# A change to a kernel

A Trainium2 kernel in raw Bass. Each change is traced through the code before it is run; then its result is given, and at the end why.

## The inputs

From the reference program:

~~~python
D_MODEL = 1024
BATCH = 1
SEQ = 128
DEPTH = 2
DEC_BATCH = 1
DEC_SEQ = 512
PAST_LEN = 128
GRID_W = 64
N_EVEN = (DEPTH + 1) // 2
N_ODD = DEPTH // 2
ADA_CHUNKS = 6
EPS = 1e-6
HY_WIDTH = D_MODEL // 2
HY_ORDER = 2
HY_BANDS = 16
HY_EMB = 1 + 2 * HY_BANDS
HY_FFN = 64
S5_WIDTH = D_MODEL // 2
S5_CH = 16
S5_GROUPS = S5_WIDTH // S5_CH
S5_P = 64
ML_WIDTH = D_MODEL
ML_HEADS = 8
ML_DH = ML_WIDTH // ML_HEADS
ML_CHUNK = 128
PK_HEADS = 8
PK_DQ = 256
PK_HALF = PK_DQ // 2
N_KEYS = 128
N_EXPERTS = N_KEYS * N_KEYS
PK_TOPK = 16
PEER_BLOCK = 128
kernel_name = 'hyena_s5_mlstm_peer_diffusion_step'
~~~

The reference program's inputs, by name, type and shape:

~~~text
x_prompt: float32 [1, 128, 1024]
x_sample: float32 [1, 512, 1024]
state_s5_re: float32 [1, 1, 2, 32, 64]
state_s5_im: float32 [1, 1, 2, 32, 64]
state_mlstm_C: float32 [1, 1, 2, 8, 128, 128]
state_mlstm_n: float32 [1, 1, 2, 8, 128]
state_mlstm_m: float32 [1, 1, 2, 8]
c: float32 [1, 1024]
c_ctx: float32 [1024]
norm_g: float32 [2, 2, 1024]
ada_w: float32 [2, 1024, 6144]
ada_b: float32 [2, 6144]
final_g: float32 [1024]
ev_w_in: float32 [1, 1024, 2048]
hy_conv_w: float32 [1, 3, 1536]
hy_conv_b: float32 [1, 1536]
hy_w1: float32 [1, 33, 64]
hy_b1: float32 [1, 64]
hy_w2: float32 [1, 64, 64]
hy_b2: float32 [1, 64]
hy_w3: float32 [1, 64, 2048]
hy_freq: float32 [1, 64]
hy_decay: float32 [1, 2048]
hy_bias: float32 [1, 2, 512]
s5_a_re: float32 [1, 2, 32, 64]
s5_a_im: float32 [1, 2, 32, 64]
s5_b_re: float32 [1, 2, 32, 64, 16]
s5_b_im: float32 [1, 2, 32, 64, 16]
s5_c_re: float32 [1, 2, 32, 16, 64]
s5_c_im: float32 [1, 2, 32, 16, 64]
s5_log_step: float32 [1, 2, 32]
s5_d: float32 [1, 512]
s5_glu_w: float32 [1, 512, 512]
s5_glu_b: float32 [1, 512]
ev_w_out: float32 [1, 1024, 1024]
od_w_in: float32 [1, 1024, 4128]
od_gate_b: float32 [1, 4, 8]
ml_conv_w: float32 [1, 3, 2048]
ml_conv_b: float32 [1, 2048]
ml_norm_g: float32 [1, 1024]
od_w_out: float32 [1, 1024, 1024]
pk_w_q: float32 [2, 1024, 2048]
pk_keys: float32 [2, 8, 2, 128, 128]
pk_u: float32 [2, 16384, 1024]
pk_v: float32 [2, 16384, 1024]
~~~

## The kernel

This version passes the check below. Parts that the changes do not touch are left out, as marked.

~~~python
import math
from contextlib import ExitStack, contextmanager
import numpy as np
import concourse.bass as bass
from concourse import mybir
F32 = mybir.dt.float32
U32 = mybir.dt.uint32
I32 = mybir.dt.int32
ALU = mybir.AluOpType
ACT = mybir.ActivationFunctionType
AX = mybir.AxisListType
P = 128
D = 1024
KD = D // P
CTX = 128
LAT = 512
TOK = CTX + LAT
NT = TOK // P
GROUPS = ((0, CTX), (CTX, TOK))
EPS = 1e-6
HALF = 512
EVEN = TOK // 2
TWO_PI = 2.0 * math.pi
PI_BELOW = 3.1415925
ROUND = 1.5 * 2.0 ** 23
def group_of(tile):
    return 0 if tile == 0 else 1
# ... lines 28 to 32 left out
        self.eng, self.sem, self.n, self.at = eng, sem, 0, 0
    def then(self, ins, mark=None):
        self.count(ins)
        self.settle(mark)
    def count(self, ins):
        self.n += 1
        ins.then_inc(self.sem, 1)
        return self.n
    def settle(self, mark=None, upto=None):
        if mark is None:
            self.eng.wait_ge(self.sem, self.at + (upto or self.n))
        else:
            wait_apart(self.eng, self.sem, self.at + self.n, mark)
    @contextmanager
    def loop(self, start, stop, per):
        before, was = self.n, self.at
# ... lines 49 to 53 left out
        self.at, self.n = was + before + (stop - start) * per, 0
# ... lines 55 to 59 left out
def stage(nc, *names):
    sems = [nc.alloc_semaphore(numbered(n)) for n in names]
    with ExitStack() as ctx:
        yield ctx, sems
    nc.clear_and_free_semaphores(sems)
    nc.all_engine_barrier()
# ... lines 66 to 71 left out
def buf(ctx, nc, name, shape, dt=F32):
    return ctx.enter_context(nc.sbuf_tensor(numbered(name), shape, dt))
MOD = 2 * 6 * D
MOD_FIRST = 2 * D
# ... lines 76 to 78 left out
    at = (6 * layer + chunk) * D
# ... lines 80 to 87 left out
ORDER = DENSE_TILES + ROW_TILES
LAST = ROW_TILES + DENSE_TILES
LAST_ROWS = 118
ND, NR = len(DENSE_TILES), len(ROW_TILES)
# ... lines 92 to 96 left out
BLOCKS = 6
# ... lines 98 to 135 left out
def experts(nc, T, ps, X, mod, gates, ident, layer, shared, HT, H, blk, first_blocks, out):
    names = [f"row_in{b}" for b in range(RING)]
    blocks = [f"block_in{b}" for b in range(BLOCKS)]
    with stage(nc, "next_in", "x_final", "squared", "ms_ready", "rooted", "h_ready",
# ... lines 140 to 159 left out
        cols = buf(ctx, nc, "picked_T", [P, ND, 3, P])
# ... lines 161 to 177 left out
        HTR = shared[:, 2 * D:4 * D].rearrange("p (k t) -> p k t", k=KD)
# ... lines 179 to 185 left out
        gain, scale, shift = rows[:, 5, :], rows[:, 6:8, :], rows[:, 8:10, :]
# ... lines 187 to 199 left out
        def hot(hots, n, count=1):
# ... lines 201 to 509 left out
        def _(dve):
# ... lines 511 to 673 left out
            def add_sums(z):
# ... lines 675 to 679 left out
                dve.sem_inc(x_final, 1)
            def normalize(j):
                t = LAST[j]
                g = group_of(t)
                dve.wait_ge(squared, j + 1)
                line.then(dve.tensor_scalar(ms[:, j:j + 1], ms[:, j:j + 1], 1.0 / D, EPS,
                                            ALU.mult, ALU.add))
                dve.reciprocal(ms[:, j:j + 1], ms[:, j:j + 1]).then_inc(ms_ready, 1)
                dve.wait_ge(rooted, j + 1)
# ... lines 689 to 713 left out
            for c in range(P):
# ... lines 715 to 719 left out
                if c == LAST_ROWS + 4:
                    for _ in taken:
                        pass
                    dve.wait_ge(next_in, 16 + 64 * (1 - layer))
# ... lines 724 to 735 left out
HYW = 512
HYF = 64
EMB = 33
HALVES = LAT // (2 * P)
DFT = P + 2 * HALVES * HALVES * P
def latent_block(m, e, src, dst):
    at = P + (2 * e + src) * HALVES * P + dst * P
    return m[:, at:at + P]
def tokens_of(t):
    if t == 0:
        return slice(0, P)
    e, k = divmod(t - 1, HALVES)
    first = CTX + 2 * P * k + e
# ... lines 749 to 765 stand in the diff
        cond = buf(ctx, nc, "cond", [P, KD, 2])
        z = buf(ctx, nc, "features", [EMB, TOK])
        w1 = buf(ctx, nc, "hy_w1", [EMB, HYF])
        w2 = buf(ctx, nc, "hy_w2", [HYF, HYF])
        w3 = buf(ctx, nc, "hy_w3", [HYF, 4 * HYW])
# ... lines 771 to 778 stand in the diff
        AB = buf(ctx, nc, "taps", [P, 2, NT, 2, HYW])
        ones = buf(ctx, nc, "ones", [P, P])
        bias = buf(ctx, nc, "mod_bias", [1, MOD_FIRST])
        cf = buf(ctx, nc, "cos_fwd", [P, DFT])
# ... lines 783 to 795 stand in the diff
        gain = tmp[:, :, :].rearrange("p o c -> p (o c)")
# ... lines 797 to 806 stand in the diff
            sp.dma_start(pos, T["pos"]).then_inc(x_in, 16)
            sp.dma_start(cf[:], T["cos_fwd"]).then_inc(dft_in, 16)
            sp.dma_start(sf[:], T["sin_fwd"]).then_inc(dft_in, 16)
            sp.wait_ge(rows_added, 4 * blocks)
# ... lines 811 to 817 stand in the diff
                    sp.dma_start(dst[g], mod_row(mod, 0, g, c)).then_inc(norm_in, 16)
        @block.gpsimd
        def _(pool):
            pool.memset(ident[:], 0.0).then_inc(ident_set, 1)
            pool.dma_start(cond[:], T["cond"]).then_inc(cond_in, 16)
            pool.dma_start(bias[:], T["ada_b"][:, 0:MOD_FIRST]).then_inc(bias_in, 16)
            pool.wait_ge(ident_set, 1)
# ... lines 825 to 847 stand in the diff
                        pe.matmul(ps[32 * j:32 * j + 2, at:at + quarter], cond_s[:, k, :],
                                  w[b % 2][:, col:col + quarter], start=(k == 0), stop=False)
                for j in range(4):
                    col = b * HALF + quarter * j
# ... lines 852 to 884 stand in the diff
                    pe.wait_ge(ctx_out, n - 1)
# ... lines 886 to 893 stand in the diff
                if n < 2:
                    pe.wait_ge(ctx_out, n + 3)
                else:
                    pe.wait_ge(dft_out, n - 1)
                for e in range(2):
                    at = (2 * (n % 2) + e) * HALF
                    for k in range(HALVES):
                        mm = pe.matmul(ps[:, at:at + HALF], latent_block((cf, sf)[way], e, k, a),
# ... lines 902 to 943 stand in the diff
                    act.wait_ge(dft_out, n - 1)
# ... lines 945 to 999 stand in the diff
                at = 2 * (n % 2) * HALF
                K = (KC, KS)[way]
                even, odd = ps[:, at:at + HALF], odd_part[:, n % 2, :]
                line.count(dve.tensor_tensor(K[:, 1 + 2 * a, o, :], even, odd, ALU.add))
                line.count(dve.tensor_tensor(K[:, 2 + 2 * a, o, :], even, odd, ALU.subtract))
                line.settle()
                dve.sem_inc(dft_out, 1)
            def first_norm(t):
                g = group_of(t)
                line.then(dve.scalar_tensor_tensor(out=H[:, t, :], in0=X[:, t, :],
# ... lines 1010 to 1063 stand in the diff
        for a, b in GROUPS:
            n = b - a - 1
            ins = dve.scalar_tensor_tensor(
# ... lines 1067 to 1073 stand in the diff
            ctx, (w_in0, w_in1, used, x_out, x_used, taps_in, conv_done, turned, vg_out,
                  dve_line, par_in, phi_set, sines_done, rows_turned, ht_out)):
        w_in = (w_in0, w_in1)
        UP = US[:, :, :].rearrange("p m (i c) -> p m i c", c=CHUNKS)
        w = spare[:, 0:2 * KD * P].rearrange("p (b n) -> p b n", b=2)
        taps = buf(ctx, nc, "conv_taps", [P, hyena, 4])
        cur = buf(ctx, nc, "conv_taps_cur", [P, 4])
        x = buf(ctx, nc, "conv_source", [P, 2, TOK])
        y = buf(ctx, nc, "conv_block", [P, 2, TOK])
        n, at = 2 * PAIRS, 2 * KD * P
# ... lines 1084 to 1090 left out
        def _(sp):
# ... lines 1092 to 1095 left out
            sp.dma_start(taps[:], T["hy_taps"]).then_inc(taps_in, 16)
            for dst, src in ((s.par, "s5_par"), (s.B, "s5_B"), (s.C, "s5_C"), (s.d32, "s5_d")):
                sp.dma_start(dst[:], T[src]).then_inc(par_in, 16)
# ... lines 1099 to 1102 left out
            for dst, src in zip(mats, ("cos_fwd", "sin_fwd", "cos_inv", "sin_inv")):
                sp.dma_start(dst[:], T[src]).then_inc(mats_in, 16)
            sp.dma_start(bias[:], T["hy_bias"].partition_broadcast(P)).then_inc(mats_in, 16)
        @block.tensor
        def _(pe):
# ... lines 1108 to 1119 left out
            def turn(i, b):
                pe.wait_ge(vg_out, 2 * i + (b + 1))
                pe.wait_ge(conv_done, 2 * i + (b + 1))
                for t in range(NT):
                    at = (4 + 2 * b) * HALF + t * P
                    mm = pe.transpose(ps[:, at:at + P], y[:, b, tokens_of(t)], ident[:])
                mm.then_inc(turned, 1)
            for n in range(2 * NT):
                t, q = n // 2, n % 2
# ... lines 1129 to 1135 stand in the diff
            pe.wait_ge(ht_out, 2 * NT)
            for b in range(2):
                products(0, b)
            with pe.Fori(1, hyena // 2) as i:
                for b in range(2):
                    products(i, b)
                    turn(i - 1, b)
            for b in range(2):
                products(hyena // 2, b)
                turn(hyena // 2 - 1, b)
# ... lines 1146 to 1148 left out
        def _(act):
            def drain(i, b, OUT, n):
                act.wait_ge(used, 2 * i + (b + 1))
                for c in range(2):
                    at = (2 * b + c) * HALF
                    ins = act.activation(OUT[:, n, c * EVEN:(c + 1) * EVEN], ps[:, at:at + EVEN],
                                         ACT.Copy)
                ins.then_inc(x_out, 1)
            def place(i, b):
                act.wait_ge(turned, 2 * i + (b + 3))
                act.activation(VG[:, :, bass.ds(i * (2 * P) + b * P, P)],
                               ps[:, (4 + 2 * b) * HALF:(4 + 2 * b) * HALF + TOK]
                               .rearrange("p (t c) -> p t c", c=P), ACT.Copy).then_inc(vg_out, 1)
# ... lines 1162 to 1168 stand in the diff
            for b in range(2):
                drain(0, b, x, b)
            act.sem_inc(vg_out, 2)
            with act.Fori(1, hyena // 2) as i:
                for b in range(2):
                    act.wait_ge(x_used, 2 * i + (b - 1))
                    drain(i, b, x, b)
                    place(i - 1, b)
            def drain_chunks(i, b, m):
                act.wait_ge(used, 2 * i + (b + 1))
                src = ps[:, 2 * b * HALF:2 * (b + 1) * HALF].rearrange(
# ... lines 1180 to 1190 left out
            act.activation(phi[7][:], phi[0][:], ACT.Sin, scale=6.283185).then_inc(sines_done, 1)
            act.activation(phi[8][:], phi[0][:], ACT.Abs).then_inc(sines_done, 1)
            act.wait_ge(sines_done, 2)
            act.activation(phi[8][:], phi[8][:], ACT.Sin, bias=s.quarter[:], scale=-6.283185
                           ).then_inc(sines_done, 1)
            for b in range(2):
                drain_chunks(hyena // 2 + 1, b, 2 + b)
# ... lines 1198 to 1203 stand in the diff
            with line.loop(0, hyena // 2, 8) as i:
                for b in range(2):
                    line.then(dve.tensor_copy(cur[:, :].unsqueeze(1),
                                              taps[:, bass.ds(i * 2 + b, 1), :]))
                    dve.wait_ge(x_out, i * 2 + (b + 1))
                    dve.wait_ge(turned, i * 2 + (b + 1))
                    short_conv(dve, line, y[:, b, :], x[:, b, :], lambda k: cur[:, k:k + 1])
                    dve.sem_inc(conv_done, 1)
                    dve.sem_inc(x_used, 1)
            s5_parameters(line, dve, s, phi, par_in, phi_set, sines_done)
def hyena_convolve(nc, ps, VG, KC, KS, MIXT, ident, mats, bias, mats_in):
    with stage(nc, "angles", "ctx_angles", "mixed", "ctx_mixed", "lines", "z_ready", "turned",
# ... lines 1216 to 1230 left out
        def _(pe):
            pe.wait_ge(mats_in, 80)
# ... lines 1233 to 1340 left out
CHUNKS = TOK // T4
# ... lines 1342 to 1363 left out
class S5Parameters:
    def __init__(self, ctx, nc):
        n = 2 * PAIRS
        def buf(ctx, nc, name, shape):
            return ctx.enter_context(nc.sbuf_tensor(numbered(name), shape, F32, side="right"))
        self.par = buf(ctx, nc, "s5_par", [P, 5, n])
        self.B = buf(ctx, nc, "s5_B", [P, 2, n, S5C])
# ... lines 1371 to 1378 left out
        self.quarter = buf(ctx, nc, "quarter_turn", [P, 1])
def s5_parameters(line, dve, s, phi, par_in, phi_set, sines_done):
    one, tt, ts = line.then, dve.tensor_tensor, dve.tensor_scalar
    n = 2 * PAIRS
    dt, r, lr, li, fr, fi, w1, w2 = phi[1:9]
    whole, pw, tmp = phi[9:12]
    phi = phi[0]
    par, B, C = s.par, s.B, s.C
# ... lines 1387 to 1447 left out
def s5(nc, T, ps, US, before, MIXT, room, ident, s, out_re, out_im, cond_s, mod, glu_w, glu_b, glu_in):
    with stage(nc, "steps_in", "dve_line", "act_line", "pool_line", "cleared", "b_set", "diag_set", "c_set", "a_set", "angle_set", "table_set", "t_raw",
# ... lines 1450 to 1457 left out
        ada_in, mod_out = (ada_in0, ada_in1), (mod_out0, mod_out1)
# ... lines 1459 to 1461 left out
        ones = buf(ctx, nc, "one_one", [1, 2])
# ... lines 1463 to 1465 left out
        par, B, C, negC, hl, r4, kept, pb, pc, quarter = (
# ... lines 1467 to 1475 left out
        A = buf(ctx, nc, "s5_decay", [P, 8, CHUNKS])
# ... lines 1477 to 1533 left out
        def _(pool):
# ... lines 1535 to 1542 left out
            def angles(m):
                s = steps[:, :].unsqueeze(1).to_broadcast(wide)
                both, hi, lo = (hl[:, c, quad(m)].unsqueeze(2).to_broadcast(wide)
# ... lines 1546 to 1924 left out
def project_and_norm(nc, T, ps, MIXT, w, w_in, X, mod, layer, shared, HT, H, blk, first_blocks, ident,
                     room):
    with stage(nc, "g_in", "rows_in", "mm_done", "bank_free", "x_line", "dve_line", "x_ready",
# ... lines 1928 to 1930 left out
        g_row, gain, scale, shift = room[0:2], room[2], room[3:5], room[5:7]
        junk, ring, tmp = room[7], room[8:10], room[10]
        ms = buf(ctx, nc, "mean_square", [P, NT])
        root = buf(ctx, nc, "root", [P, NT])
        HTR = shared[:, 2 * D:4 * D].rearrange("p (k t) -> p k t", k=KD)
# ... lines 1936 to 2032 left out
MLH = 8
# ... lines 2034 to 2036 left out
    R = 2 * TOK
    blocks = 2 * MLH
# ... lines 2039 to 2048 left out
        taps = buf(ctx, nc, "conv_taps", [P, blocks, 4])
        cur = buf(ctx, nc, "conv_taps_cur", [P, 4])
        src = buf(ctx, nc, "conv_source", [P, TOK])
# ... lines 2052 to 2056 left out
        raw = flat4[:, 0:4 * TOK].rearrange("h (j s) -> h j s", j=4)
# ... lines 2058 to 2281 left out
def mlstm_cells(nc, T, ps, QK, KT, VX, HM, negM, COLS, KEEP, ident, out_C, out_n, w_at, w_out_in):
    with stage(nc, "cn_in", "v_ones", "mask_line", "mask_done", "keys_turned", "keys_out", "pair_set",
# ... lines 2284 to 2292 left out
        mask = buf(ctx, nc, "mask", [P, 2, P])
# ... lines 2294 to 2425 left out
        def _(dve):
# ... lines 2427 to 2445 left out
            for n, (p, i) in enumerate(steps):
# ... lines 2447 to 2484 left out
                for d, t in enumerate(tiles(i)):
                    out = HM[:, t, heads(p), :]
                    row = found[:, d, :, 0:P]
# ... lines 2488 to 2490 left out
                    else:
                        if i:
                            one(tt(row, row, by, ALU.mult))
                        else:
                            row = nd[:, d, :, 0:P]
# ... lines 2496 to 2500 left out
def finish_and_project(nc, T, ps, HM, O, MIXT, w_at, w_in, X, mod, shared, HT, H, blk, first_blocks,
                       ident, w_room, rows):
    layer = 1
    with stage(nc, "norm_in", "g_in", "rows_in", "late_in", "head_ms", "head_root", "mixed", "turned",
# ... lines 2505 to 2515 left out
        HTR = shared[:, 2 * D:4 * D].rearrange("p (k t) -> p k t", k=KD)
        first, second, third = ORDER[0:3]
        tmp, g_latent = rows
        norm_row, squares = H[:, 0, :], H[:, 1, :].rearrange("p (h v) -> p h v", v=P)
# ... lines 2520 to 2523 left out
        scale = (O[:, third, :], w_room[0])
# ... lines 2525 to 2546 left out
        def _(pe):
            def turn(name):
                s, i = TURNS.index(name), int(name[1])
                if name[0] == "F":
                    pe.wait_ge(mixed, i + 1)
                    src = heads_of(ORDER[i])
                else:
                    pe.wait_ge(h_ready, i + 1)
                    src = h_of(i)
# ... lines 2556 to 2589 left out
        def _(act):
# ... lines 2591 to 2593 left out
            def turned_out(name):
                s, i = TURNS.index(name), int(name[1])
                t = ORDER[i]
                if name[0] == "F":
                    out, col = MIXT, t
                else:
                    out, col = (HT, i) if i < ND else (HTR, i - ND)
# ... lines 2601 to 2626 left out
        def _(dve):
# ... lines 2628 to 2646 left out
            for i, t in enumerate(ORDER):
# ... lines 2648 to 2650 left out
                for c in range(2):
# ... lines 2652 to 2654 left out
                    col = slice(c * HALF, (c + 1) * HALF)
# ... lines 2656 to 2658 left out
                    tt(X[:, t, col], X[:, t, col], tmp[:, col], ALU.add).then_inc(x_line, 1)
                dve.wait_ge(x_line, 2 * i + 2)
                dve.sem_inc(x_ready, 1)
# ... lines 2662 to 2665 left out
                dve.wait_ge(squared, i + 1)
                one(dve.tensor_scalar(ms[:, i:i + 1], ms[:, i:i + 1], 1.0 / D, EPS, ALU.mult,
                                      ALU.add))
                dve.reciprocal(ms[:, i:i + 1], ms[:, i:i + 1]).then_inc(ms_ready, 1)
                dve.wait_ge(rooted, i + 1)
# ... lines 2671 to 2679 left out
def trunk(nc, T, O):
# ... lines 2681 to 2683 left out
    with ExitStack() as ctx:
        ps = ctx.enter_context(nc.psum_tensor("banks", [P, 8 * HALF], F32))
        X = buf(ctx, nc, "X", [P, NT, D])
        ident = buf(ctx, nc, "ident", [P, P])
        cond_s = buf(ctx, nc, "cond_s", [P, KD, 2])
        def right(c, name, shape):
            return c.enter_context(nc.sbuf_tensor(numbered(name), shape, F32, side="right"))
# ... lines 2691 to 2693 left out
        mats_in, w_in0, w_in1, first0, first1, glu_in = ctx.enter_context(
            carried(nc, "mats_in", "w_out_in", "w_out_in", "first_blocks", "first_blocks", "glu_in"))
        kept, held = ctx.enter_context(ExitStack()), ctx.enter_context(ExitStack())
        with ExitStack() as c1:
            scans = c1.enter_context(ExitStack())
            MIXT = buf(c1, nc, "MIXT", [P, KD, TOK])
            US = buf(c1, nc, "US", [P, 4, TOK])
            with ExitStack() as c0:
                KC = buf(c0, nc, "KC", [P, NT, 2, HYW])
                KS = buf(c0, nc, "KS", [P, NT, 2, HYW])
                H = MIXT[:, :, :].rearrange("p k t -> p (k t)").rearrange("p (t d) -> p t d", d=D)
                start(nc, T, ps, X, ident, cond_s, mod, KC, KS,
                      MIXT[:, :, :].rearrange("p k t -> p (k t)"),
                      US[:, :, :].rearrange("p a t -> p (a t)"), H)
                VG = buf(c0, nc, "VG", [P, NT, 3 * HYW])
                mats = [buf(c0, nc, n, [P, DFT]) for n in ("cos_fwd", "sin_fwd", "cos_inv", "sin_inv")]
                bias = buf(c0, nc, "hy_bias", [P, 2, HYW])
# ... lines 2711 to 2717 stand in the diff
            room = buf(c1, nc, "norm_rows", [P, 11, D])
            glu_b = buf(c1, nc, "glu_b", [P, 4])
            glu_w = room[:, 0:2, :].rearrange("p a d -> p (a d)").rearrange("p (k n) -> p k n", k=4)
            s5(nc, T, ps, US, before_chunks, MIXT, room, ident, par, O["s5_re"], O["s5_im"], cond_s,
               mod, glu_w, glu_b[:], glu_in)
            scans.close()
            shared = right(kept, "shared", [P, 3 * 2 * D])
            HT, H, blk = front(held)
# ... lines 2726 to 2731 left out
        with ExitStack() as c1:
# ... lines 2733 to 2738 left out
            HT = shared[:, 0:KD * TOK].rearrange("p (k t) -> p k t", k=KD)
# ... lines 2740 to 2742 left out
            with ExitStack() as c2:
# ... lines 2744 to 2752 left out
                MIXT = VX[:, :, :, :].rearrange("p t h v -> p (t h v)")[:, 0:KD * TOK].rearrange(
                    "p (k t) -> p k t", k=KD)
                shared = right(kept, "shared", [P, 3 * 2 * D])
                HT, H, blk = front(held)
# ... lines 2757 to 2764 left out
def host_arrays(inp):
# ... lines 2766 to 2777 left out
    quarter = D // 4
# ... lines 2779 to 2785 left out
    feats, times = [], np.ones((2, NT, P), f)
    order = np.concatenate([np.arange(TOK)[tokens_of(t)] for t in range(NT)])
    for g, n in ((0, CTX), (1, LAT)):
# ... lines 2789 to 2792 left out
        own = t[order[CTX:] - CTX] if g else t
        times[0, g:g + 1 + 3 * g] = -own.reshape(-1, P)
        times[1, g, 0] = 0.0
        w = (2 * np.arange(n)[None] + 1) * np.arange(n)[:, None] % (4 * n) * (math.pi / (2 * n))
        parts = [w[e::2, 0:n // 2] for e in range(2)] if g else [w]
        for name, fn in (("cos", np.cos), ("sin", np.sin)):
            for way in ("fwd", "inv"):
                blocks = [fn(v) if way == "fwd" else fn(v).T / n for v in parts]
# ... lines 2801 to 2808 left out
    def taps(w, b):
        return np.concatenate([w, b[None]]).reshape(4, -1, P).transpose(2, 1, 0)
# ... lines 2811 to 2843 left out
def kernel(**inputs):
# ... lines 2845 to 2849 left out
    T = {n[3:-5]: nc.dram_tensor(n, a.shape, mybir.dt.from_np(a.dtype), kind="ExternalInput").ap()
         for n, a in arrays.items()}
    O = {n: nc.dram_tensor(f"out_{n}_dram", shape, F32, kind="ExternalOutput").ap()
# ... lines 2853 to 2858 left out
~~~

## The check

Each version is built for the chip and then run in the instruction-level simulator with its race detector on. The run must end, and the outputs must be finite and agree with the reference within bounds. A version can fail by a data race, a semaphore race, a deadlock, NaN or inf, wrong values, a read of memory that it has not written, or a refusal by the build. The simulator fills memory that was never written with NaN and refuses most reads of bytes that still belong to an earlier tile.

## Change 1, to the kernel above

~~~diff
--- before.py
+++ after.py
@@ -749,17 +749,17 @@
     return slice(first, first + 2 * P - 1, 2)
 def start(nc, T, ps, X, ident, cond_s, mod, KC, KS, spare, spare_rows, H):
     blocks = MOD_FIRST // HALF
-    with stage(nc, "cond_in", "small_in", "decay_in", "ada_in0", "ada_in1", "x_in", "bias_in",
-               "dft_in", "ident_set", "cond_ready", "ada_used", "rows_added", "mod_out", "x_ready",
-               "layer_done", "args_ready", "sines_done", "taps_raw", "env_done", "taps_done",
-               "ab_ready", "sq_done", "sums_done", "rooted", "sqrt_done", "dft_done", "dft_out",
-               "dve_line", "act_line", "ones_set", "norm_in", "squared", "ms_ready", "row_root",
-               "ctx_out", "norm_set", "norm_spread", "odd_out") as (
-            ctx, (cond_in, small_in, decay_in, ada_in0, ada_in1, x_in, bias_in, dft_in, ident_set,
-                  cond_ready, ada_used, rows_added, mod_out, x_ready, layer_done, args_ready,
-                  sines_done, taps_raw, env_done, taps_done, ab_ready, sq_done, sums_done, rooted,
-                  sqrt_done, dft_done, dft_out, dve_line, act_line, ones_set, norm_in, squared,
-                  ms_ready, row_root, ctx_out, norm_set, norm_spread, odd_out)):
+    with stage(nc, "cond_in", "first_in", "small_in", "decay_in", "ada_in0", "ada_in1", "x_in",
+               "bias_in", "dft_in", "ident_set", "cond_ready", "ada_used", "rows_added", "mod_out",
+               "x_ready", "layer_done", "args_ready", "sines_done", "taps_raw", "env_done",
+               "taps_done", "ab_ready", "sq_done", "sums_done", "rooted", "sqrt_done", "dft_done",
+               "dft_out", "dve_line", "act_line", "ones_set", "norm_in", "squared", "ms_ready",
+               "row_root", "ctx_out", "norm_set", "odd_out") as (
+            ctx, (cond_in, first_in, small_in, decay_in, ada_in0, ada_in1, x_in, bias_in, dft_in,
+                  ident_set, cond_ready, ada_used, rows_added, mod_out, x_ready, layer_done,
+                  args_ready, sines_done, taps_raw, env_done, taps_done, ab_ready, sq_done,
+                  sums_done, rooted, sqrt_done, dft_done, dft_out, dve_line, act_line, ones_set,
+                  norm_in, squared, ms_ready, row_root, ctx_out, norm_set, odd_out)):
         ada_in = (ada_in0, ada_in1)
         ms = buf(ctx, nc, "mean_square", [P, NT])
         row_scale = buf(ctx, nc, "root", [P, NT])
@@ -771,8 +771,8 @@
         col = buf(ctx, nc, "hy_cols", [HYF, 3])
         times = buf(ctx, nc, "hy_times", [P, 2, NT])
         decay = buf(ctx, nc, "decay", [P, 4 * HYW])
-        arg = buf(ctx, nc, "sine_arg", [HYF, TOK])
-        turn = buf(ctx, nc, "sine_turn", [HYF, TOK])
+        arg = buf(ctx, nc, "sine_arg", [HYF, 2, EVEN])
+        turn = buf(ctx, nc, "sine_turn", [HYF, 2, EVEN])
         h = buf(ctx, nc, "sine", [HYF, TOK])
         env = buf(ctx, nc, "envelope", [P, 4 * HYW])
         tmp = buf(ctx, nc, "bwd_taps", [P, 2, HYW])
@@ -783,13 +783,12 @@
         sf = buf(ctx, nc, "sin_fwd", [P, DFT])
         block = ctx.enter_context(nc.Block())
         A, B = AB[:, 0], AB[:, 1]
-        four = ps[:, 0:4 * HALF]
         sq = env
         rows = buf(ctx, nc, "mod_rows", [2, MOD_FIRST])
-        one_at = buf(ctx, nc, "one_column", [P, 31])
+        one_at = buf(ctx, nc, "one_column", [P, 63])
         odd_part = buf(ctx, nc, "odd_part", [P, 2, HYW])
-        norm16 = buf(ctx, nc, "norm_rows16", [16, P])
-        own_norm = env[0:16, :].rearrange("p (j c) -> p j c", c=P)
+        norm = buf(ctx, nc, "norm_rows", [P, P])
+        own_norm = env[:, :].rearrange("p (j c) -> p j c", c=P)
         pos = spare[:, 0:(NT - 1) * D].rearrange("p (t d) -> p t d", d=D)
         w = [K[:, :, :, :].rearrange("p t o c -> p (t o c)")[:, 0:KD * HALF] for K in (KC, KS)]
         junk = spare[:, (NT - 1) * D:NT * D]
@@ -797,10 +796,15 @@
         scale = [spare_rows[:, g * D:(g + 1) * D] for g in range(2)]
         shift = [decay[:, g * D:(g + 1) * D] for g in range(2)]
         quarter = HALF // 4
+        SUMS = 4 * HALF
+        def raw_at(u):
+            return u % 3 * 2 * HALF
+        def rows_at(b):
+            return (6 + b % 2) * HALF + b // 2 * quarter
         @block.sync
         def _(sp):
-            for dst, src in ((z, "hy_z"), (w1, "hy_w1"), (w2, "hy_w2"), (col, "hy_cols"),
-                             (w3, "hy_w3"), (times, "hy_times")):
+            sp.dma_start(z[:], T["hy_z"]).then_inc(first_in, 16)
+            for dst, src in ((w2, "hy_w2"), (w3, "hy_w3"), (times, "hy_times")):
                 sp.dma_start(dst[:], T[src]).then_inc(small_in, 16)
             sp.dma_start(decay[:], T["hy_decay"].partition_broadcast(P)).then_inc(decay_in, 16)
             sp.dma_start(X[:], T["x"]).then_inc(x_in, 16)
@@ -811,7 +815,7 @@
             sp.dma_start(mod[:, 0:MOD_FIRST], rows[:]).then_inc(mod_out, 16)
             sp.wait_ge(ab_ready, NT)
             sp.dma_start(gain, T["norm_g"][0, 0].partition_broadcast(P)).then_inc(norm_in, 16)
-            sp.wait_ge(env_done, NT)
+            sp.wait_ge(env_done, 2 * NT)
             sp.wait_ge(mod_out, 16)
             for g in range(2):
                 for dst, c in ((scale, 1), (shift, 0)):
@@ -825,23 +829,34 @@
             pool.affine_select(out=ident[:], in_=ident[:], compare_op=ALU.not_equal, fill=1.0,
                                base=0, pattern=[[-1, P]], channel_multiplier=1
                                ).then_inc(ident_set, 1)
-            pool.wait_ge(small_in, 6 * 16)
+            pool.wait_ge(small_in, 3 * 16)
             for b in range(blocks):
                 if b >= 2:
                     pool.wait_ge(ada_used, b - 1)
                 pool.dma_start(w[b % 2], T["ada_first"][b]).then_inc(ada_in[b % 2], 16)
             pool.wait_ge(ident_set, 2)
-            pool.wait_ge(x_in, 32)
-            pool.tensor_tensor(X[:, 1:NT, :], X[:, 1:NT, :], pos, ALU.add).then_inc(x_ready, 1)
         @block.tensor
         def _(pe):
-            def sine_layer(wl, src):
-                pe.matmul(ps[0:HYF, 0:HALF], wl[:], src[:, 0:HALF], start=True, stop=True)
-                pe.matmul(ps[0:HYF, HALF:TOK], wl[:], src[:, HALF:TOK],
-                          start=True, stop=True).then_inc(layer_done, 1)
+            def sine_layer(wl, src, layer, half):
+                if layer:
+                    pe.wait_ge(sines_done, half + 1)
+                cols = slice(half * EVEN, (half + 1) * EVEN)
+                pe.matmul(ps[0:HYF, (2 * layer + half) * HALF:(2 * layer + half) * HALF + EVEN], wl[:],
+                          src[:, cols], start=True, stop=True).then_inc(layer_done, 1)
+            def raw(u):
+                t, o = divmod(u, 2)
+                if u >= 3:
+                    pe.wait_ge(taps_done, u - 2)
+                for d in range(2):
+                    j, at = 2 * o + d, raw_at(u) + d * HALF
+                    mm = pe.matmul(ps[:, at:at + HALF], h[:, t * P:(t + 1) * P],
+                                   w3[:, j * HYW:(j + 1) * HYW], start=True, stop=True)
+                mm.then_inc(taps_raw, 1)
             def modulation(b):
                 pe.wait_ge(ada_in[b % 2], 16 * (b // 2 + 1))
-                at = (4 + b) * HALF
+                if b >= 2:
+                    pe.wait_ge(rows_added, 4 * (b - 1))
+                at = rows_at(b)
                 for k in range(KD):
                     for j in range(4):
                         col = k * HALF + quarter * j
@@ -852,33 +867,40 @@
                     mm = pe.matmul(ps[32 * j:32 * j + 2, at:at + quarter], ones[0:1, 0:2],
                                    bias[:, col:col + quarter], start=False, stop=True)
                 mm.then_inc(ada_used, 1)
-            pe.wait_ge(small_in, 6 * 16)
-            sine_layer(w1, z)
-            pe.wait_ge(sines_done, 1)
-            sine_layer(w2, h)
+            def sums(t):
+                pe.wait_ge(sq_done, t + 1)
+                for n in range(2 * KD):
+                    q, row = n % 4, 2 * group_of(t) + n % KD // 4
+                    mm = pe.matmul(ps[32 * q:32 * q + 32, SUMS:SUMS + P],
+                                   one_at[:, 31 - row:63 - row], sq[:, n * P:(n + 1) * P],
+                                   start=(t == 0 and n < 4), stop=(t == NT - 1 and n >= 2 * KD - 4))
+                mm.then_inc(sums_done, 1)
+            pe.wait_ge(first_in, 3 * 16)
+            for half in range(2):
+                sine_layer(w1, z, 0, half)
+            pe.wait_ge(small_in, 3 * 16)
+            for half in range(2):
+                sine_layer(w2, h, 1, half)
             pe.wait_ge(cond_ready, 1)
             pe.wait_ge(ones_set, 1)
             pe.wait_ge(bias_in, 16)
-            pe.wait_ge(sines_done, 2)
-            for t in range(NT):
-                if t:
-                    pe.wait_ge(taps_done, t)
-                for j in range(4):
-                    mm = pe.matmul(ps[:, j * HALF:(j + 1) * HALF], h[:, t * P:(t + 1) * P],
-                                   w3[:, j * HYW:(j + 1) * HYW], start=True, stop=True)
-                mm.then_inc(taps_raw, 1)
-                if t < blocks:
-                    modulation(t)
+            pe.wait_ge(args_ready, 3)
+            pe.wait_ge(sines_done, 3)
+            raw(0)
+            pe.wait_ge(args_ready, 4)
+            raw(1)
+            pe.wait_ge(sines_done, 4)
+            raw(2)
+            modulation(0)
+            raw(3)
+            raw(4)
+            modulation(1)
+            for u in range(5, 2 * NT):
+                raw(u)
+            modulation(2)
+            modulation(3)
             pe.wait_ge(dft_in, 32)
-            pe.wait_ge(taps_done, NT)
-            def sums(t):
-                pe.wait_ge(sq_done, t + 1)
-                for n in range(2 * KD):
-                    row = KD * group_of(t) + n % KD
-                    mm = pe.matmul(ps[0:16, 4 * HALF:4 * HALF + P], one_at[:, 15 - row:31 - row],
-                                   sq[:, n * P:(n + 1) * P], start=(t == 0 and n == 0),
-                                   stop=(t == NT - 1 and n == 2 * KD - 1))
-                mm.then_inc(sums_done, 1)
+            pe.wait_ge(taps_done, 2 * NT)
             pe.wait_ge(ab_ready, 1)
             for n in range(4):
                 if n >= 2:
@@ -886,8 +908,6 @@
                 at = 2 * (n % 2) * HALF
                 pe.matmul(ps[:, at:at + HALF], (cf, sf)[n // 2][:, 0:P], AB[:, n // 2, 0, n % 2, :],
                           start=True, stop=True).then_inc(dft_done, 1)
-            pe.wait_ge(rows_added, 4 * blocks)
-            sums(0)
             pe.wait_ge(ab_ready, NT)
             for n in range(8):
                 a, way, o = n // 4, n // 2 % 2, n % 2
@@ -902,42 +922,43 @@
                                        AB[:, way, 1 + HALVES * e + k, o, :],
                                        start=(k == 0), stop=(k == HALVES - 1))
                 mm.then_inc(dft_done, 1)
-                if n + 1 < NT:
-                    sums(n + 1)
+                if n < NT:
+                    sums(n)
+            pe.wait_ge(rows_added, 4 * blocks)
             pe.wait_ge(norm_set, 1)
             for b in range(4):
-                mm = pe.matmul(ps[:, (4 + b) * HALF:(5 + b) * HALF], ones[0:16, :],
-                               env[0:16, b * HALF:(b + 1) * HALF], start=True, stop=True)
-            mm.then_inc(norm_spread, 1)
+                pe.matmul(ps[:, (4 + b) * HALF:(5 + b) * HALF], ones[:],
+                          env[:, b * HALF:(b + 1) * HALF], start=True, stop=True)
         @block.scalar
         def _(act):
             line = Line(act, act_line)
-            act.wait_ge(cond_in, 16)
-            act.activation(cond_s[:], cond[:], ACT.Silu).then_inc(cond_ready, 1)
-            act.wait_ge(decay_in, 16)
-            line.then(act.activation(decay[:], decay[:], ACT.Abs))
-            for layer in range(2):
-                act.wait_ge(args_ready, layer + 1)
-                act.activation(h[:], arg[:], ACT.Sin).then_inc(sines_done, 1)
-            act.wait_ge(small_in, 6 * 16)
-            for t in range(NT):
-                if t:
-                    act.wait_ge(taps_done, t)
-                act.activation(env[:], decay[:], ACT.Exp,
-                               scale=times[:, 0, t:t + 1]).then_inc(env_done, 1)
-            for b in range(blocks):
+            act.dma_start(w1[:], T["hy_w1"]).then_inc(first_in, 16)
+            act.dma_start(col[:], T["hy_cols"]).then_inc(first_in, 16)
+            def mod_copy(b):
                 act.wait_ge(ada_used, b + 1)
-                at = (4 + b) * HALF
+                at = rows_at(b)
                 for k in range(4):
                     col = b * HALF + quarter * k
                     act.activation(rows[:, col:col + quarter],
                                    ps[32 * k:32 * k + 2, at:at + quarter], ACT.Copy
                                    ).then_inc(rows_added, 1)
-            for n in range(4):
-                act.wait_ge(dft_done, n + 1)
-                at = 2 * (n % 2) * HALF
-                act.activation((KC, KS)[n // 2][:, 0, n % 2, :], ps[:, at:at + HALF], ACT.Copy
-                               ).then_inc(ctx_out, 1)
+            def envelope(u):
+                t, o = divmod(u, 2)
+                if u >= 2:
+                    act.wait_ge(taps_done, u - 1)
+                act.activation(env[:, o * 2 * HYW:(o + 1) * 2 * HYW],
+                               decay[:, o * 2 * HYW:(o + 1) * 2 * HYW], ACT.Exp,
+                               scale=times[:, 0, t:t + 1]).then_inc(env_done, 1)
+            def squares(t):
+                act.wait_ge(ab_ready, t + 1)
+                if t:
+                    act.wait_ge(sums_done, t)
+                for n, v in enumerate((A, B)):
+                    ins = act.activation(sq[:, n * 2 * HYW:(n + 1) * 2 * HYW],
+                                         v[:, t].rearrange("p o c -> p (o c)"), ACT.Square)
+                    line.count(ins)
+                line.settle()
+                act.sem_inc(sq_done, 1)
             def odd_copy(n):
                 act.wait_ge(dft_done, 4 + n + 1)
                 if n >= 2:
@@ -945,55 +966,84 @@
                 at = (2 * (n % 2) + 1) * HALF
                 act.activation(odd_part[:, n % 2, :], ps[:, at:at + HALF], ACT.Copy
                                ).then_inc(odd_out, 1)
+            act.wait_ge(cond_in, 16)
+            act.activation(cond_s[:], cond[:], ACT.Silu).then_inc(cond_ready, 1)
             for n in range(4):
-                odd_copy(n)
-            act.wait_ge(x_ready, 1)
+                act.wait_ge(args_ready, n + 1)
+                act.activation(h[:, n % 2 * EVEN:(n % 2 + 1) * EVEN], arg[:, n % 2, :], ACT.Sin
+                               ).then_inc(sines_done, 1)
+                if n == 1:
+                    act.wait_ge(decay_in, 16)
+                    line.then(act.activation(decay[:], decay[:], ACT.Abs))
+            act.wait_ge(small_in, 3 * 16)
+            for u in range(2 * NT):
+                envelope(u)
+                if u in (4, 6):
+                    mod_copy(u // 2 - 2)
             for t in range(NT):
                 if t:
                     act.wait_ge(squared, t)
+                act.wait_ge(x_ready, max(t, 1))
                 act.activation(junk, X[:, t, :], ACT.Square,
                                accum_out=ms[:, t:t + 1]).then_inc(squared, 1)
+            mod_copy(2)
+            mod_copy(3)
+            act.wait_ge(taps_done, 2 * NT)
+            for n in range(4):
+                act.wait_ge(dft_done, n + 1)
+                at = 2 * (n % 2) * HALF
+                act.activation((KC, KS)[n // 2][:, 0, n % 2, :], ps[:, at:at + HALF], ACT.Copy
+                               ).then_inc(ctx_out, 1)
+            squares(0)
             act.wait_ge(ms_ready, 1)
             act.activation(row_scale[:], ms[:], ACT.Sqrt).then_inc(row_root, 1)
-            act.wait_ge(rooted, 1)
-            act.activation(norm16[:], norm16[:], ACT.Sqrt).then_inc(sqrt_done, 1)
-            for n in range(4, 8):
+            for n in range(8):
                 odd_copy(n)
+                if n + 1 < NT:
+                    squares(n + 1)
+                if n == NT:
+                    act.wait_ge(rooted, 1)
+                    act.activation(norm[:], norm[:], ACT.Sqrt).then_inc(sqrt_done, 1)
         @block.vector
         def _(dve):
             line = Line(dve, dve_line)
             line.then(dve.memset(ones[:], 1.0))
             dve.sem_inc(ones_set, 1)
-            dve.wait_ge(small_in, 6 * 16)
             line.then(dve.memset(one_at[:], 0.0))
-            line.then(dve.memset(one_at[:, 15:16], 1.0))
-            for layer in range(2):
-                dve.wait_ge(layer_done, layer + 1)
-                line.then(dve.tensor_scalar(arg[:], ps[0:HYF, 0:TOK], col[:, layer:layer + 1],
-                                            col[:, 2:3], ALU.add, ALU.mult))
-                reduce_turns(dve, line, arg, turn)
+            line.then(dve.memset(one_at[:, 31:32], 1.0))
+            dve.wait_ge(first_in, 3 * 16)
+            for n in range(4):
+                layer, half = divmod(n, 2)
+                dve.wait_ge(layer_done, n + 1)
+                if layer:
+                    dve.wait_ge(sines_done, half + 1)
+                line.then(dve.tensor_scalar(arg[:, half], ps[0:HYF, n * HALF:n * HALF + EVEN],
+                                            col[:, layer:layer + 1], col[:, 2:3], ALU.add, ALU.mult))
+                reduce_turns(dve, line, arg[:, half], turn[:, half])
                 dve.sem_inc(args_ready, 1)
-            for t in range(NT):
-                dve.wait_ge(taps_raw, t + 1)
-                dve.wait_ge(env_done, t + 1)
-                raw = four.rearrange("p (o d c) -> p o d c", o=2, d=2)
-                e = env[:, :].rearrange("p (o d c) -> p o d c", o=2, d=2)
-                dve.tensor_tensor(A[:, t], raw[:, :, 0, :], e[:, :, 0, :], ALU.mult)
-                line.then(dve.scalar_tensor_tensor(out=tmp[:], in0=raw[:, :, 1, :],
-                                                   scalar=times[:, 1, t:t + 1],
-                                                   in1=e[:, :, 1, :], op0=ALU.mult, op1=ALU.mult))
-                dve.sem_inc(taps_done, 1)
-                dve.tensor_tensor(B[:, t], A[:, t], tmp[:], ALU.subtract)
+            def taps(t):
+                for o in range(2):
+                    u = 2 * t + o
+                    dve.wait_ge(taps_raw, u + 1)
+                    dve.wait_ge(env_done, u + 1)
+                    fwd, bwd = (ps[:, raw_at(u) + d * HALF:raw_at(u) + (d + 1) * HALF]
+                                for d in range(2))
+                    e = env[:, o * 2 * HYW:(o + 1) * 2 * HYW].rearrange("p (d c) -> p d c", d=2)
+                    line.count(dve.tensor_tensor(A[:, t, o], fwd, e[:, 0], ALU.mult))
+                    line.then(dve.scalar_tensor_tensor(out=tmp[:, o], in0=bwd,
+                                                       scalar=times[:, 1, t:t + 1], in1=e[:, 1],
+                                                       op0=ALU.mult, op1=ALU.mult))
+                    dve.sem_inc(taps_done, 1)
+                line.count(dve.tensor_tensor(B[:, t], A[:, t], tmp[:], ALU.subtract))
                 line.then(dve.tensor_tensor(A[:, t], A[:, t], tmp[:], ALU.add))
                 dve.sem_inc(ab_ready, 1)
-            def squares(t):
+            for t in range(NT):
+                taps(t)
+                if t == 1:
+                    dve.wait_ge(x_in, 32)
                 if t:
-                    dve.wait_ge(sums_done, t)
-                for n, v in enumerate((A, B)):
-                    v = v[:, t].rearrange("p o c -> p (o c)")
-                    line.count(dve.tensor_tensor(sq[:, n * 2 * HYW:(n + 1) * 2 * HYW], v, v, ALU.mult))
-                line.settle()
-                dve.sem_inc(sq_done, 1)
+                    dve.tensor_tensor(X[:, t, :], X[:, t, :], pos[:, t - 1, :], ALU.add
+                                      ).then_inc(x_ready, 1)
             def spectrum(n):
                 a, way, o = n // 4, n // 2 % 2, n % 2
                 dve.wait_ge(odd_out, n + 1)
@@ -1010,54 +1060,48 @@
                                                    scalar=row_scale[:, t:t + 1], in1=scale[g],
                                                    op0=ALU.mult, op1=ALU.mult))
                 line.then(dve.tensor_tensor(H[:, t, :], H[:, t, :], shift[g], ALU.add))
-            squares(0)
-            for t in range(1, NT):
-                squares(t)
-                spectrum(t - 1)
+            dve.wait_ge(x_ready, NT - 1)
             dve.wait_ge(squared, NT)
             line.then(dve.tensor_scalar(ms[:], ms[:], 1.0 / D, EPS, ALU.mult, ALU.add))
             dve.reciprocal(ms[:], ms[:]).then_inc(ms_ready, 1)
-            dve.wait_ge(sums_done, NT)
-            line.then(dve.tensor_scalar(norm16[:], ps[0:16, 4 * HALF:4 * HALF + P], 0.5, EPS,
-                                        ALU.mult, ALU.add))
-            dve.reciprocal(norm16[:], norm16[:]).then_inc(rooted, 1)
-            spectrum(4)
+            spectrum(0)
+            spectrum(1)
             dve.wait_ge(norm_in, 80)
             for g in range(2):
                 line.count(dve.scalar_tensor_tensor(out=scale[g], in0=scale[g], scalar=1.0, in1=gain,
                                                     op0=ALU.add, op1=ALU.mult))
             line.settle()
+            dve.wait_ge(row_root, 1)
+            spectrum(2)
+            first_norm(0)
+            spectrum(3)
+            first_norm(1)
+            spectrum(4)
+            dve.wait_ge(sums_done, NT)
+            line.then(dve.tensor_scalar(norm[:], ps[:, SUMS:SUMS + P], 0.5, EPS, ALU.mult, ALU.add))
+            dve.reciprocal(norm[:], norm[:]).then_inc(rooted, 1)
+            first_norm(2)
+            spectrum(5)
             dve.wait_ge(sqrt_done, 1)
-            own = [16, 16, P]
-            dve.tensor_tensor(own_norm, norm16[:, :].unsqueeze(1).to_broadcast(own),
-                              ident[0:16, 0:16].unsqueeze(2).to_broadcast(own), ALU.mult
+            dve.wait_ge(ident_set, 2)
+            mask = ident[:, :].rearrange("p (q r) -> p r q", r=32)[:, 0:4, :]
+            dve.tensor_tensor(own_norm.rearrange("p (r q) c -> p r q c", q=4),
+                              norm[:, :].unsqueeze(1).unsqueeze(1).to_broadcast([P, 4, 4, P]),
+                              mask.unsqueeze(3).to_broadcast([P, 4, 4, P]), ALU.mult
                               ).then_inc(norm_set, 1)
-            spectrum(5)
-            dve.wait_ge(row_root, 1)
-            first_norm(0)
-            first_norm(1)
+            first_norm(3)
             spectrum(6)
-            first_norm(2)
-            first_norm(3)
+            first_norm(4)
             spectrum(7)
-            first_norm(4)
-            dve.wait_ge(norm_spread, 1)
-            dve.wait_ge(ctx_out, 4)
-            for t in range(NT):
-                at = (4 + 2 * group_of(t)) * HALF
-                for K in (KC, KS):
-                    v = K[:, t].rearrange("p o c -> p (o c)")
-                    line.count(dve.tensor_tensor(v, v, ps[:, at:at + 2 * HALF], ALU.mult))
-            line.settle()
 def reduce_turns(dve, line, arg, turn):
     hi = 6.28125
-    line.then(dve.tensor_scalar(turn[:], arg[:], 1.0 / TWO_PI, ROUND, ALU.mult, ALU.add))
-    line.then(dve.tensor_scalar(turn[:], turn[:], ROUND, None, ALU.subtract))
-    line.then(dve.scalar_tensor_tensor(out=arg[:], in0=turn[:], scalar=-hi, in1=arg[:],
+    line.then(dve.tensor_scalar(turn, arg, 1.0 / TWO_PI, ROUND, ALU.mult, ALU.add))
+    line.then(dve.tensor_scalar(turn, turn, ROUND, None, ALU.subtract))
+    line.then(dve.scalar_tensor_tensor(out=arg, in0=turn, scalar=-hi, in1=arg,
                                        op0=ALU.mult, op1=ALU.add))
-    line.then(dve.scalar_tensor_tensor(out=arg[:], in0=turn[:], scalar=-(TWO_PI - hi),
-                                       in1=arg[:], op0=ALU.mult, op1=ALU.add))
-    line.then(dve.tensor_scalar(arg[:], arg[:], PI_BELOW, -PI_BELOW, ALU.min, ALU.max))
+    line.then(dve.scalar_tensor_tensor(out=arg, in0=turn, scalar=-(TWO_PI - hi),
+                                       in1=arg, op0=ALU.mult, op1=ALU.add))
+    line.then(dve.tensor_scalar(arg, arg, PI_BELOW, -PI_BELOW, ALU.min, ALU.max))
 def short_conv(dve, line, out, x, taps):
     line.then(dve.tensor_scalar(out, x, taps(1), taps(3), ALU.mult, ALU.add))
     for tap, lead in ((0, 1), (2, 0)):
@@ -1067,7 +1111,7 @@
                 out=out[:, a + lead:a + lead + n], in0=x[:, a + 1 - lead:a + 1 - lead + n],
                 scalar=taps(tap), in1=out[:, a + lead:a + lead + n], op0=ALU.mult, op1=ALU.add)
         line.then(ins)
-def even_inputs(nc, T, ps, H, HT, VG, US, ident, mats, bias, mats_in, s, spare):
+def even_inputs(nc, T, ps, H, HT, VG, US, KC, KS, ident, mats, bias, mats_in, s, spare):
     hyena, blocks = 3 * HYW // P, 16
     with stage(nc, "w_in0", "w_in1", "used", "x_out", "x_used", "taps_in", "conv_done", "turned",
                "vg_out", "dve_line", "par_in", "phi_set", "sines_done", "rows_turned", "ht_out") as (
@@ -1129,7 +1173,7 @@
                 if n >= 4:
                     pe.wait_ge(ht_out, n - 3)
                 for k in range(4):
-                    at = (4 + n % 4) * HALF + k * P
+                    at = n % 4 * HALF + k * P
                     mm = pe.transpose(ps[:, at:at + P], H[:, t, (4 * q + k) * P:(4 * q + k + 1) * P],
                                       ident[:])
                 mm.then_inc(rows_turned, 1)
@@ -1162,7 +1206,7 @@
             for n in range(2 * NT):
                 t, q = n // 2, n % 2
                 act.wait_ge(rows_turned, n + 1)
-                at = (4 + n % 4) * HALF
+                at = n % 4 * HALF
                 act.activation(HT[:, 4 * q:4 * q + 4, t * P:(t + 1) * P],
                                ps[:, at:at + HALF].rearrange("p (k c) -> p k c", k=4),
                                ACT.Copy).then_inc(ht_out, 1)
@@ -1198,6 +1242,12 @@
         @block.vector
         def _(dve):
             line = Line(dve, dve_line)
+            for t in range(NT):
+                at = (4 + 2 * group_of(t)) * HALF
+                for K in (KC, KS):
+                    v = K[:, t].rearrange("p o c -> p (o c)")
+                    line.count(dve.tensor_tensor(v, v, ps[:, at:at + 2 * HALF], ALU.mult))
+            line.settle()
             dve.wait_ge(rows_turned, 2 * NT)
             dve.wait_ge(taps_in, 16)
             dve.sem_inc(turned, 2)
@@ -2711,7 +2761,7 @@
                 with ExitStack() as c2:
                     HT = buf(c2, nc, "HT", [P, KD, TOK])
                     par = S5Parameters(scans, nc)
-                    even_inputs(nc, T, ps, H, HT, VG, US, ident, mats, bias, mats_in, par,
+                    even_inputs(nc, T, ps, H, HT, VG, US, KC, KS, ident, mats, bias, mats_in, par,
                                 MIXT[:, :, :].rearrange("p k t -> p (k t)"))
                 hyena_convolve(nc, ps, VG, KC, KS, MIXT, ident, mats, bias, mats_in)
             before_chunks = buf(c1, nc, "states_before", [P, 4, TOK])
~~~

### Trace

1. The hunks, in order.
 - `stage` names: `first_in` added, `norm_spread` removed.
 - `arg`/`turn` become [HYF, 2, EVEN]; `one_at` grows to 63 columns; `norm16` [16,P] becomes `norm` [P,P]; `own_norm` covers all of `env`.
 - New bank helpers: `raw_at` (banks 0-5), `rows_at` (6, 7), `SUMS` (bank 4).
 - SP/ACT/Pool: `first_in` is split from `small_in`; the `pos` add leaves Pool; the shift load waits `env_done` 10.
 - PE: half sine layers, `raw(u)` by order, reordered `modulation`, quadrant `sums`, 128-row norm spread.
 - ACT: half sines, half envelopes, `squares`, per-tile `x_ready`.
 - DVE: matching halves, `taps`, X adds, new `own_norm`; final K scaling removed.
 - `reduce_turns` takes APs.
 - `even_inputs`: transposes move to banks 0-3, and DVE scales KC/KS from banks 4-7.

2. Inputs. `first_in` gets z (SP), w1 and col (ACT): 48, which PE and DVE wait in full. `small_in` gets w2, w3, times: 48. DVE lost its `small_in` wait and reads `times[:, 1, t:t + 1]`; is that ordered? It waits `env_done` u+1, and ACT passed `act.wait_ge(small_in, 3 * 16)` before the first envelope, so yes. In ACT, `col` is reassigned only inside `mod_copy`, so the DMA still names the buffer.

3. Sine halves. Layer/half n writes bank n, columns 0-319. DVE n=2 waits `sines_done` 1 before overwriting `arg[:, 0]`; n=3 waits 2. PE's second layer waits `sines_done` half+1. ACT's n=2 write of `h` half 0 follows `args_ready` 3, which follows `layer_done` 3, the reader's completion. Closed.

4. `raw`. u=0 goes to banks 0-1 after `args_ready` 3, when DVE has read both. u=1 goes to banks 2-3 after `args_ready` 4. u=2 uses banks 4-5 after `sines_done` 4. u=0 and u=1 read only h columns 0-127, covered by `sines_done` 3. u=3 reuses 0-1 after `taps_done` 1; u=9 reuses 0-1 after 7, which is u=6's read. The envelope's half buffer at u waits `taps_done` u-1, the release of u-2. `tmp` is settled at the end of each tile.

5. Modulation. b=0..3 use banks 6, 7, 6, 7; b=2 waits `rows_added` 4 and b=3 waits 8. Does b=2's start in bank 6 harm b=0? By the Trainium skill's PSUM page, start clears bits over bank × quadrant and keeps data; b=0 has been copied anyway. Deadlock question: ACT's `mod_copy(0)` follows envelope 4 (`taps_done` 3, needing `raw(2)`), while PE's `modulation(0)` precedes `raw(3)`. `mod_copy(1)` follows envelope 6 (`taps_done` 5, needing `raw(4)`), and `modulation(1)` follows `raw(4)`. Neither waits on the other's later work.

6. X. DVE waits `x_in` 32 at t=1, then adds tiles 1-4, bringing `x_ready` to 4. ACT waits 1, 1, 2, 3, 4. Tile 0 is loaded by the first. H shares memory with `pos` and `junk`; `first_norm` comes after `x_ready` 4 and `squared` 5, so both users have finished. `mod_copy(2)` after this loop needs PE past `raw(9)`, and DVE's last add depends on nothing from modulation 2.

7. Sums. `one_at` has its 1 at column 31; slice 31-row to 63-row is 32 wide with the 1 at `row`. n=0..15 gives q=n%4 and row 2g+o: partitions 32q+2g+o. Start occurs at n=0..3 of t=0, once per quadrant, the granularity that page gives. Other rows accumulate exact zeros, so `norm` there is sqrt(1/1e-6)=1000, finite. Is `one_at` ready, since `ones_set` precedes its memsets? PE waits `sq_done`, behind `ab_ready`, behind those settled memsets. Bank 4 was released by `taps_done` 10.

8. Latent order. ACT: `squares(0)`, root, `odd_copy(0)`, `squares(1)`, and so on; PE: n=0, `sums(0)`, n=1, `sums(1)`. n=2 needs `dft_out` 1 from `spectrum(0)`, which needs only `odd_out` 1. DVE blocks on `norm_in` 80 after `spectrum(1)`: its chain is `mod_out`, then `rows_added` 16, already issued on ACT before this point. At DVE's `sums_done` 5, PE's n=4 needs `dft_out` 3, given by `spectrum(2)`. ACT waits `rooted` after `odd_copy(5)`; that copy needs `dft_out` 4 from `spectrum(3)`, before the root. `spectrum(5)` then has `odd_out` 6. No cycle; n=7 needs `dft_out` 6, supplied before the `sqrt_done` wait.

9. Norm spread. `mask[p, r, q]` is ident at column 32q+r, so `own_norm` index j=4r+q retains only partition 32q+r. Block b of `env` holds r=b; summing over partitions with `ones` gives columns q·128+c in bank 4+b. `at = (4 + 2 * group_of(t)) * HALF` covers both o. Operands have three free dimensions, within the 3-D pattern. `env`'s readers ended at `sums_done` 5; banks 6-7 ended at `rows_added` 16; bank 4's DVE read precedes `norm_set`.

10. The last PE matmuls carry no increment, and the next stage's DVE reads banks 4-7 at once. Does anything join them? Between lie the exit of `nc.Block()` and `nc.all_engine_barrier()`. The Trainium skill's PSUM page warns that dispatch is not completion, so this rests on the block exit draining engines, whose code is not printed. The printed code already depends on it: the stage clears semaphores there, and the final `drain_chunks` into US shows no printed in-stage reader. K tile 0 by ACT crosses the same join.

11. `even_inputs`. Transposes and ACT reads stay in banks 0-3; products reuse 0-3 after `ht_out` 10. `turn` writes banks 4-7 only after `conv_done` 1, which DVE raises after its ten scalings settle. Then `line.loop` begins with n=10; its printed end formula includes `before`. The loop's per remains 2·(1+3)=8.

12. Space grows by 128 bytes for `one_at`; the printed total at this stage is near 204,248 bytes against about 212,992, a margin over 5 KiB, and the semaphore count is unchanged. `reduce_turns` without `[:]` gets APs here; any other caller stands in omitted lines.

13. Weighing: no count, bank or index disagreed. The riskiest access is DVE's read of banks 4-7 in the next stage, closed by the block exit and `nc.all_engine_barrier()`, with a possible race the residual risk. The forecast is a pass.

Verdict before the run: it passes the check (chance of passing: 83 in 100).

### Result

The version passed the check. It also gave the right result on a Trainium2 chip.

## Why change 1 passed

A near version failed with a data race:

~~~text
RaceCondition: Single-core race (core 0)
READ(ident_0) without proper synchronization with prior op WRITE(ident_0) which is Pool instruction #9, but this READ is only synchronized with Pool instructions through #5.
Prior Instruction I-77 :  PL TensorScalarAffineSelect out=[dt.float32@ident_0_set:[[128, 128], [1, 128]]] in=[R[Pool_val_1065353216_78], dt.float32@ident_0_set:[[128, 128], [1, 128]]] base=0 pattern=[[-1, 128]] channel_multiplier=1 compare_op=AluOpType.not_equal fill_value=nan  update:S[ident_set_0]++1
[cut]
~~~

From that version to this one:

~~~diff
--- before.py
+++ after.py
@@ -1084,4 +1084,5 @@
             spectrum(5)
             dve.wait_ge(sqrt_done, 1)
+            dve.wait_ge(ident_set, 2)
             mask = ident[:, :].rearrange("p (q r) -> p r q", r=32)[:, 0:4, :]
             dve.tensor_tensor(own_norm.rearrange("p (r q) c -> p r q c", q=4),
~~~

The place most easily broken is DVE's read of `ident` for `own_norm`. Pool builds `ident` with `pool.memset` and `affine_select`, the second raising `ident_set` to 2. The new code reads `ident` across all 128 partitions on DVE, and `dve.wait_ge(ident_set, 2)` orders that read after the write.

The near version differs by that one line. Its message reports a READ of `ident_0` without synchronization with the `TensorScalarAffineSelect` write, which updates `ident_set_0`. The reading instruction is cut off. It is the `mask` operand of the `own_norm` product: outside Pool that is the one read of `ident` in `start`, the added wait stands directly before it on DVE, and the version with the wait passed.

The kernel before the change had no such wait on DVE and passed. There Pool ran `pool.wait_ge(ident_set, 2)` and then the `pos` add, raising `x_ready`. ACT waited for `x_ready` before raising `squared`, and DVE waited for `squared` before reading `ident`. The change moves the add to DVE, so `x_ready` no longer carries Pool's wait for `ident_set` 2. The remaining Pool wait orders only Pool.

The rule comes from the message: a read must be synchronized with the prior write. The architecture page agrees that engines run in parallel and synchronize only through semaphores.

The trace in hindsight. The forecast was right, but its reasons miss the access that the near version shows as a real risk. Step 1 notes that "the `pos` add leaves Pool", yet no step asks what ordering went with it. Step 9 works out the `ident` mask correctly without asking whether Pool has finished writing `ident`, and `dve.wait_ge(ident_set, 2)` is never quoted.

Recounted: 10 scalings, 8 increments per loop trip, 204,248 bytes from the buffers printed, partitions 32q+2g+o.

Step 10 rests on block-exit code that is not printed; the pass shows that the checker accepts the join across the stages. Step 12 leaves out `mod`, whose declaration is in omitted lines.

To carry over. When work moves from one engine to another, check what ordering its semaphore also carried: here taking the `pos` add off Pool removed DVE's only printed path to the finished `ident`, and the new read needed its own wait on `ident_set`.
